# A change to a kernel

A Trainium2 kernel in Tile. Each change is traced through the code before it is run; then its result is given, and at the end why.

## The inputs

From the reference program:

~~~python
D_MODEL = 1024
BATCH = 1
SEQ = 2048
DEPTH = 1
GRID_W = 64
CTX_LEN = 256
N_MIXERS = 3
EPS = 1e-6
D_FF = -(-8 * D_MODEL // (3 * 256)) * 256
D_RNN = (4 * D_MODEL // 3) // 256 * 256
LRU_BLOCK_W = 128
LRU_BLOCKS = D_RNN // LRU_BLOCK_W
LRU_C = 8.0
CONV_W = 4
CONV_LEFT = 2
NA_HEAD_DIM = 64
NA_HEADS = D_MODEL // NA_HEAD_DIM
WIN_ROWS = 8
WIN_COLS = 16
HG_DK = 128
HG_HEADS = D_MODEL // HG_DK
HG_DV = D_MODEL // HG_HEADS
HG_CHUNK = 64
kernel_name = 'hybrid_rglru_natten_hgrn2_prefix_trunk'
_drawn_inputs = setup_inputs
def setup_inputs(seed: int = 0) -> dict:
    key = jax.random.key(seed)
    ks = iter(jax.random.split(key, 32))
    def nrm(shape, scale):
        return scale * jax.random.normal(next(ks), shape, jnp.float32)
    n_a, n_b, n_c = [len(range(kind, DEPTH, N_MIXERS)) for kind in range(N_MIXERS)]
    u = jax.random.uniform(next(ks), (n_a, 2, D_RNN), jnp.float32, 0.9, 0.999)
    s = u ** (1.0 / LRU_C)
    inp = {}
    inp['x'] = nrm((BATCH, SEQ, D_MODEL), 1.0)
    inp['c'] = nrm((BATCH, D_MODEL), 1.0)
    inp['ctx'] = nrm((BATCH, CTX_LEN, D_MODEL), 1.0)
    inp['c_ctx'] = nrm((D_MODEL,), 1.0)
    inp['mod_w'] = nrm((DEPTH, D_MODEL, 6 * D_MODEL), D_MODEL ** -0.5)
    inp['mod_b'] = nrm((DEPTH, 6 * D_MODEL), 0.02)
    inp['norm_mix_g'] = 1.0 + nrm((DEPTH, D_MODEL), 0.02)
    inp['norm_ffn_g'] = 1.0 + nrm((DEPTH, D_MODEL), 0.02)
    inp['ffn_w_gu'] = nrm((DEPTH, D_MODEL, 2 * D_FF), D_MODEL ** -0.5)
    inp['ffn_w_down'] = nrm((DEPTH, D_FF, D_MODEL), D_FF ** -0.5)
    inp['lru_w_in'] = nrm((n_a, D_MODEL, 2 * D_RNN), D_MODEL ** -0.5)
    inp['lru_conv_w'] = nrm((n_a, CONV_W, D_RNN), CONV_W ** -0.5)
    inp['lru_conv_b'] = nrm((n_a, D_RNN), 0.02)
    inp['lru_gate_w'] = nrm((n_a, 2, 2, LRU_BLOCKS, LRU_BLOCK_W, LRU_BLOCK_W), LRU_BLOCK_W ** -0.5)
    inp['lru_gate_b'] = nrm((n_a, 2, 2, D_RNN), 0.02)
    inp['lru_lambda'] = jnp.log(s) - jnp.log1p(-s)
    inp['lru_w_out'] = nrm((n_a, D_RNN, D_MODEL), D_RNN ** -0.5)
    inp['na_w_qkv'] = nrm((n_b, D_MODEL, 3 * D_MODEL), D_MODEL ** -0.5)
    inp['na_q_norm_g'] = 1.0 + nrm((n_b, NA_HEAD_DIM), 0.02)
    inp['na_k_norm_g'] = 1.0 + nrm((n_b, NA_HEAD_DIM), 0.02)
    inp['na_rpb'] = nrm((n_b, NA_HEADS, 2 * WIN_ROWS - 1, 2 * WIN_COLS - 1), 0.05)
    inp['na_w_o'] = nrm((n_b, D_MODEL, D_MODEL), D_MODEL ** -0.5)
    inp['hg_w_in'] = nrm((n_c, D_MODEL, 5 * D_MODEL), D_MODEL ** -0.5)
    inp['hg_lb_logits'] = nrm((DEPTH, D_MODEL), 0.1)
    inp['hg_norm_g'] = 1.0 + nrm((n_c, HG_DV), 0.02)
    inp['hg_w_o'] = nrm((n_c, D_MODEL, D_MODEL), D_MODEL ** -0.5)
    return inp
def setup_inputs(seed=0):
    import zlib
    import numpy as np
    out = dict(_drawn_inputs(seed))
    spreads = {}
    factors = {'ctx': 3.35, 'norm_mix_g': 3.055, 'norm_ffn_g': 8.0, 'lru_gate_b': 8.0}
    for name, (base, spread) in spreads.items():
        noise = np.random.default_rng([zlib.crc32(name.encode()), seed]).standard_normal(out[name].shape)
        drawn = base * np.exp(spread * noise) if base else spread * noise
        out[name] = __import__('jax').numpy.asarray(drawn.astype(out[name].dtype))
    for name, factor in factors.items():
        out[name] = (out[name] * factor).astype(out[name].dtype)
    return out
~~~

## The kernel

This version passes the check below. Parts that the changes do not touch are left out, as marked.

~~~python
import concourse.bass as bass
import concourse.tile as tile
from concourse import mybir
from concourse.masks import make_identity
F32 = mybir.dt.float32
F32R = mybir.dt.float32r
I32 = mybir.dt.int32
AF = mybir.ActivationFunctionType
ALU = mybir.AluOpType
PSUM = bass.MemoryType.PSUM
P = 128
D = 1024
KD = D // P
R = 1280
NB = R // P
FF = 2816
NF = FF // P
T = 2048
C = 512
NC_ = T // C
TC = 256
EPS = 1e-6
LRU_C = 8.0
LD = 10
KIND = dict(r="rec", g="gate", z="z")
ORDER = (
# ... lines 27 to 31 left out
class ByTag:
    def __init__(self, pools, groups):
        self.pool = {t: p for p, g in zip(pools, groups) for t in g}
    def tile(self, shape, dtype, *, tag, **kw):
        return self.pool[tag].tile(shape, dtype, tag=tag, **kw)
class Trunk:
    def __init__(self, tc, io):
        self.tc, self.nc, self.io = tc, tc.nc, io
        self.last_table = self.turn = self.after = None
    def table(self, ins):
        if self.last_table is not None:
            self.behind(ins, self.last_table)
        self.last_table = ins.ins.name
        return ins
    def in_turn(self, ins):
        if self.turn is not None:
            if self.turn:
                self.behind(ins, self.turn)
            self.turn = ins.ins.name
        return ins
    def behind(self, ins, name):
        self.tc.add_manual_dep(
            ins.ins, name, mybir.DependencyInfo(mybir.DependencyClass.NoSync, mybir.DependencyReason.DATA),
            reason="order within a queue")
    def act(self, out, in_, func, bias=0.0, scale=1.0):
        return self.table(self.nc.scalar.activation(out, in_, func, bias=bias, scale=scale))
    def split_w(self, raw, name, eng_h=None, eng_l=None):
        nc = self.nc
        n = raw.shape[-1]
        pool, b = (self.wp, 3) if n == 1024 else (self.te, 2)
        h = pool.tile([P, n], F32R, tag=f"wh{n}", name=f"wh_{name}", bufs=b)
        l = pool.tile([P, n], F32R, tag=f"wl{n}", name=f"wl_{name}", bufs=b)
        if eng_h == "v":
            nc.vector.tensor_copy(h, raw)
        else:
            self.in_turn(nc.scalar.copy(h, raw))
        (eng_l or nc.vector).tensor_tensor(out=l, in0=raw, in1=h.bitcast(F32), op=ALU.subtract)
        return h, l
    def unit(self, src, name, **kw):
        n = src.shape[-1]
        pool, b = (self.wp, 3) if n == 1024 else (self.te, 1)
        with self.tc.high_priority(offset=self.w_off):
            raw = pool.tile([P, n], F32, tag=f"raw{n}", name=f"raw_{name}", bufs=b)
            dma = self.nc.sync.dma_start(raw, src)
            self.last_raw = dma.ins.name
            if self.after:
                self.behind(dma, self.after)
            return self.split_w(raw, name, **kw)
    def mm3(self, ps, w, x, first, last, shared=False):
        mm = self.nc.tensor.matmul
        ins = mm(ps, w[0], x[0], start=first, stop=False, skip_group_check=shared)
        mm(ps, w[0], x[1], start=False, stop=False, skip_group_check=shared)
        mm(ps, w[1], x[0], start=False, stop=last, skip_group_check=shared)
        return ins
    def bank(self, name, n=C):
        t = self.pp.tile([P, C], F32, tag="ps", name=name, bufs=7)
        return t[:, :n]
    def rstd_of(self, ss, name):
        nc = self.nc
        n = ss.shape[-1]
        sm = lambda s, dt=F32: self.sp.tile([P, n], dt, tag=f"rs_{s}{n}", name=f"{name}_{s}", bufs=2)
# ... lines 93 to 97 left out
        for _ in range(3):
# ... lines 99 to 103 left out
    def spread(self, y, name):
        nc = self.nc
        n = y.shape[-1]
        diag = self.sp.tile([P, n, P], F32, tag="diag", name=f"{name}_diag", bufs=1)
        nc.vector.tensor_tensor(
            out=diag, in0=self.ident.unsqueeze(1).broadcast_to((P, n, P)),
            in1=y.unsqueeze(2).broadcast_to((P, n, P)), op=ALU.mult)
        ps = self.bank(f"{name}_bc", n * P)
        nc.tensor.matmul(ps, self.ones, diag.rearrange("p n t -> p (n t)"), start=True, stop=True)
        return ps
    def bc_sbuf(self, ps, name):
        n = ps.shape[-1]
        bc = self.sp.tile([P, C], F32, tag="bc", name=f"bc{name}", bufs=2)[:, :n]
        self.nc.scalar.copy(bc, ps)
        return bc
    def constants(self, first):
        nc, cp, io = self.nc, self.cp, self.io
        self.ident = cp.tile([P, P], F32, name="ident")
        make_identity(nc, self.ident)
        self.ones = cp.tile([P, P], F32, name="ones")
        nc.vector.memset(self.ones, 1.0)
        def load(key, shape):
            t = cp.tile(list(shape), F32, name=f"c_{key}")
            nc.sync.dma_start(t, io[key])
            return t
# ... lines 129 to 133 left out
        self.sc = cp.tile([P, KD, 2], F32, name="silu_c")
        self.act(self.sc, cc, AF.Silu)
        self.mb1 = cp.tile([P, 48], F32, name="mod_b1")
        nc.vector.tensor_scalar_add(self.mb1, self.mod_b, 1.0)
    def constants_rest(self):
        nc, cp, io = self.nc, self.cp, self.io
        def load(key, shape):
            t = cp.tile(list(shape), F32, name=f"c_{key}")
            nc.sync.dma_start(t, io[key])
            return t
        self.conv_w = load("conv_w", (P, NB, 4))
        self.conv_b = load("conv_b", (P, NB))
# ... lines 146 to 148 left out
        self.state = cp.tile([P, 2, NB], F32, name="state")
        self.halo = cp.tile([P, NB, 4], F32, name="halo")
        self.edge = cp.tile([P, NB, 3, 2], F32, name="edge")
    def decay(self):
        nc, cp, lam = self.nc, self.cp, self.lam
        v = nc.vector
        t = lambda s: cp.tile([P, 2 * NB], F32, name=f"sp_{s}")
# ... lines 156 to 171 left out
        self.c_a = cp.tile([P, 2, NB], F32, name="c_a")
        self.c_t = cp.tile([P, 2, NB], F32, name="c_t")
        v.tensor_scalar_mul(self.c_a.rearrange("p d n -> p (d n)"), p, -LRU_C)
        v.tensor_scalar_mul(self.c_t.rearrange("p d n -> p (d n)"), p, 0.5 * LRU_C)
    def mod_first(self):
        nc = self.nc
        self.A = self.cp.tile([P, KD, 2], F32, name="A_mix")
        self.B = self.cp.tile([P, KD, 2], F32, name="B_mix")
        z = self.wp.tile([P, KD, P], F32, tag="raw1024", name="mod_z", bufs=3)
        nc.gpsimd.memset(z, 0.0)
        st = self.te.tile([P, KD, P], F32R, tag="xtok", name="mod_st", bufs=1)
        nc.vector.tensor_copy(z[:, :, 0:2], self.sc)
        nc.vector.tensor_copy(st, z)
        nc.vector.tensor_tensor(out=st[:, :, 2:4], in0=self.sc, in1=st[:, :, 0:2].bitcast(F32), op=ALU.subtract)
        sel = self.cp.tile([P, 2], F32, name="sel")
        nc.vector.tensor_tensor(out=sel, in0=self.ident[:, 0:2], in1=self.ident[:, 2:4], op=ALU.add)
        self.mod_st, self.sel = st, sel
        self.sc_row = self.te.tile([P, D], F32, tag="row", name="silu_row", bufs=1)
# ... lines 190 to 192 left out
    def mod_quarter(self, q):
        nc, st, sel = self.nc, self.mod_st, self.sel
        ps = self.bank(f"ps_mod{q}")
        for k in range(KD):
            raw = self.tp.tile([P, C], F32, tag="i", name=f"raw_modf{q}_{k}", bufs=self.ni)
            self.last_mod = nc.sync.dma_start(raw, self.io["mod_f"][q, k]).ins.name
            tags, bufs = (("a", "a"), self.na) if k % 3 == 0 else (("uh", "ul"), self.nu)
            h, l = (self.te.tile([P, C], F32R, tag=tag, name=f"w{s}_modf{q}_{k}", bufs=bufs)
                    for s, tag in zip("hl", tags))
            nc.scalar.copy(h, raw)
            (nc.gpsimd if k % 3 == 0 else nc.vector).tensor_tensor(out=l, in0=raw, in1=h.bitcast(F32), op=ALU.subtract)
            for w in (h, l):
                nc.tensor.matmul(ps, st[:, k, :], w, start=(k == 0 and w is h), stop=(k == KD - 1 and w is l))
        rows = self.tp.tile([P, C], F32, tag="g", name=f"mod_rows{q}", bufs=2)
        nc.scalar.copy(rows, ps)
        pc = self.pp.tile([P, C], F32, tag="st", name=f"ps_modc{q}", bufs=1)[:, :8].rearrange("p (i s) -> p i s", s=2)
        for i in range(4):
            mm = nc.tensor.matmul(pc[:, i, :], rows[:, i * P : (i + 1) * P], sel,
                                  start=(i == 0), stop=(i == 3), skip_group_check=True)
        self.mod_done = mm.ins.name
        kb, part = (q // 2) * 4, q % 2
        ks = slice(kb, kb + 4)
        wide = lambda t: t.unsqueeze(2).broadcast_to((P, 4, 2))
        if part == 0:
            nc.vector.tensor_tensor(out=self.B[:, ks, :], in0=pc, in1=wide(self.mod_b[:, ks]), op=ALU.add)
        else:
            nc.vector.tensor_tensor(out=self.A[:, ks, :], in0=pc, in1=wide(self.mb1[:, KD + kb : KD + kb + 4]),
                                    op=ALU.add)
            ins = nc.vector.tensor_tensor(out=self.A[:, ks, :], in0=self.A[:, ks, :], in1=wide(self.g_mix[:, ks]),
                                          op=ALU.mult)
            self.scale_done = ins.ins.name
    def mod_rest(self, m):
        nc = self.nc
        if m == 2 * KD:
            self.modv = self.cp.tile([P, 32], F32, name="modv")
        raw = self.wp.tile([P, D], F32, tag="raw1024", name=f"raw_mod{m}", bufs=3)
# ... lines 229 to 235 left out
        if m == 5 * KD - 1:
            self.A2 = self.cp.tile([P, KD], F32, name="A_ffn")
            nc.vector.scalar_tensor_tensor(out=self.A2, in0=self.modv[:, 16:24], scalar=1.0,
                                           in1=self.g_ffn, op0=ALU.add, op1=ALU.mult)
    def norm1_load(self, seg, j):
        t0 = seg * C + j * P
        xt = self.te.tile([P, D], F32, tag="xtok", name=f"xtok{seg}_{j}", bufs=1)
        self.behind(self.nc.sync.dma_start(xt, self.io["x"][t0 : t0 + P]), self.last_raw)
        return xt
    def norm1_stats(self, seg, j, xt):
        nc = self.nc
        n = C // P
        if j == 0:
            self.ss = self.sp.tile([P, n], F32, tag=f"ss{n}", name=f"ss{seg}", bufs=2)
        self.behind(nc.scalar.activation(xt, xt, AF.Square, accum_out=self.ss[:, j : j + 1]), self.last_X)
        return self.rstd_of(self.ss, f"rstd{seg}") if j == n - 1 else None
    def first_loads(self, seg):
# ... lines 253 to 257 left out
        for k in range(0, KD, w):
            if seg < 0:
                t = self.te.tile([P, w, n], F32, tag="u", name=f"xc{k}", bufs=self.nu)
            else:
                t = self.tp.tile([P, w, n], F32, tag="r", name=f"x0_{k}", bufs=self.nr)
# ... lines 263 to 265 left out
    def first_stats(self, xs):
        nc = self.nc
        n0 = TC // P
        ps = self.bank("ss_first", n0 + C // P)
        for s, n, c0 in ((-1, TC, 0), (0, C, n0)):
            acc = self.tp.tile([P, C + 8], F32, tag="X", name=f"acc{s}", bufs=2)[:, :n]
            for k in range(KD):
                sq = acc
                if k:
                    sq = self.tp.tile([P, C], F32, tag="g", name=f"sq{s}_{k}", bufs=2)[:, :n]
# ... lines 276 to 282 left out
        return {-1: y[:, :n0], 0: y[:, n0:]}
    def first_scale(self, xs, bc, after=None):
        for x in xs:
            ins = self.nc.vector.tensor_tensor(out=x, in0=x, in1=bc, op=ALU.mult)
            if after:
                self.behind(ins, after)
    def norm1_apply(self, seg, bc, xs=None, ks=range(KD)):
# ... lines 290 to 293 left out
        for k in ks:
            if xs is None:
                xr = self.te.tile([P, C], F32, tag="xr", name=f"xr{seg}_{k}", bufs=3)
                dma = nc.sync.dma_start(xr, self.io["x_t"][seg][:, k, :])
                if self.after:
                    self.behind(dma, self.after)
            else:
                xr = xs[k]
            a, b = self.A[:, k, s : s + 1], self.B[:, k, s : s + 1]
            if xs is None:
                nc.vector.scalar_tensor_tensor(out=xr, in0=xr, scalar=a, in1=bc, op0=ALU.mult, op1=ALU.mult)
            else:
                nc.vector.tensor_scalar(out=xr, in0=xr, scalar1=a, scalar2=b, op0=ALU.mult, op1=ALU.add)
            if seg < 0:
                hl = self.hp.tile([P, 2, TC], F32R, tag="hx0", name=f"hc{k}", bufs=KD)
                h, l = hl[:, 0, :], hl[:, 1, :]
            else:
                ring = ("hx1", "hx0", "hx1", "hx1")[seg] if k < KD // 2 else ("hx1", "hx1", "hx0", "hx1")[seg]
                bufs = KD if ring == "hx0" else 2 * KD
                h = self.hp.tile([P, C], F32R, tag=ring, name=f"hh{seg}_{k}", bufs=bufs)
                l = self.hp.tile([P, C], F32R, tag=ring, name=f"hl{seg}_{k}", bufs=bufs)
            if xs is None:
                nc.scalar.activation(h, xr, AF.Identity, bias=b, scale=1.0)
                nc.vector.scalar_tensor_tensor(
                    out=l, in0=xr, scalar=b, in1=h.bitcast(F32), op0=ALU.add, op1=ALU.subtract)
            else:
                nc.scalar.copy(h, xr)
                (nc.gpsimd if seg < 0 else nc.vector).tensor_tensor(out=l, in0=xr, in1=h.bitcast(F32), op=ALU.subtract)
            out.append((h, l))
        return out
    def slot(self, tag, seg, n, w, dt=F32):
        if seg >= 0:
            return self.te.tile([P, C + 2], dt, tag=tag, name=f"{tag}{seg}_{n}", bufs=self.nu)[:, :w]
        if n % 2 == 0:
            self.packed[tag] = self.te.tile([P, 2, TC], dt, tag=tag, name=f"{tag}c_{n}", bufs=self.nu)
        return self.packed[tag][:, n % 2]
    def gate_slot(self, tag, seg, n, d, w):
        bufs = dict(r=self.nr, i=self.ni, a=self.na)[tag]
        if seg >= 0:
            return self.tp.tile([P, C + 2], F32, tag=tag, name=f"{tag}{seg}_{n}_{d}", bufs=bufs)[:, :w]
        if d == 0:
            self.packed[tag] = self.tp.tile([P, 2, TC], F32, tag=tag, name=f"{tag}c_{n}", bufs=bufs)
        return self.packed[tag][:, d]
    def u_tiles(self, seg, n, w):
        return (self.slot("u", seg, n, w), self.slot("uh", seg, n, w, F32R), self.slot("ul", seg, n, w, F32R))
    def rec_unit(self, seg, n, w, hx):
        nc = self.nc
        L = TC if seg < 0 else C
        ps = self.bank(f"ps_rec{seg}_{n}", L)
        for k in range(KD):
            ws = slice(k * P, (k + 1) * P)
            mm = self.mm3(ps, (w[0][:, ws], w[1][:, ws]), hx[k], k == 0, k == KD - 1)
            if k == 0 and (seg, n) == (0, 1):
                self.behind(mm, self.mod_done)
        with self.tc.high_priority(offset=150):
            return self.conv(seg, n, ps, L)
    def conv(self, seg, n, ps, L):
        nc = self.nc
        X = self.tp.tile([P, C + 8], F32, tag="X", name=f"X{seg}_{n}", bufs=2)
        if seg <= 0:
            nc.gpsimd.memset(X[:, 0:4], 0.0)
        else:
            nc.gpsimd.tensor_copy(X[:, 0:4], self.halo[:, n, :])
        if seg < 0 or seg == NC_ - 1:
            nc.gpsimd.memset(X[:, 4 + L : 6 + L], 0.0)
        self.last_X = nc.scalar.copy(X[:, 4 : 4 + L], ps).ins.name
        if 0 <= seg < NC_ - 1:
            nc.gpsimd.tensor_copy(self.halo[:, n, :], X[:, C : C + 4])
        j0 = 2 if seg <= 0 else 0
        j1 = TC + 2 if seg < 0 else (C + 2 if seg == NC_ - 1 else C)
        w_ = j1 - j0
        u, uh, ul = self.u_tiles(seg, n, w_)
        nc.vector.tensor_scalar(out=u, in0=X[:, j0:j1], scalar1=self.conv_w[:, n, 0:1],
                                scalar2=self.conv_b[:, n : n + 1], op0=ALU.mult, op1=ALU.add)
        for i in range(1, 4):
            nc.vector.scalar_tensor_tensor(out=u, in0=X[:, j0 + i : j1 + i], scalar=self.conv_w[:, n, i : i + 1],
                                           in1=u, op0=ALU.mult, op1=ALU.add)
        nc.vector.tensor_copy(uh, u)
        nc.vector.tensor_tensor(out=ul, in0=u, in1=uh.bitcast(F32), op=ALU.subtract)
        start = 0 if seg <= 0 else seg * C - 2
        return dict(seg=seg, n=n, u=u, uh=uh, ul=ul, w=w_, start=start)
    def gate_unit(self, seg, n, w, hx, direct=False):
        nc = self.nc
        ps = self.bank(f"ps_gate{seg}_{n}")
        for k in range(KD):
            ws = slice(k * P, (k + 1) * P)
            mm = self.mm3(ps, (w[0][:, ws], w[1][:, ws]), hx[k], k == 0, k == KD - 1)
            if k == 0 and (seg, n) == (0, 0):
                self.behind(mm, self.mod_done)
        if direct:
            g = self.tp.tile([P, C], F32, tag="i", name=f"g{seg}_{n}", bufs=self.ni)
            self.act(g, ps, AF.Gelu_apprx_tanh)
            return g
        g = self.tp.tile([P, C], F32, tag="g", name=f"g{seg}_{n}", bufs=2)
        nc.scalar.copy(g, ps)
        nc.sync.dma_start(self.d_g[n][:, seg * C : (seg + 1) * C], g)
    def z_unit(self, U, gw):
        nc = self.nc
        seg, w, n = U["seg"], U["w"], U["n"]
        U["dirs"] = (0,) if 0 <= seg < NC_ - 1 else (0, 1)
        H = TC + 2
        U["r"], U["i"] = [], []
        for d in range(2):
            r = self.gate_slot("r", seg, n, d, w)
            i = self.gate_slot("i", seg, n, d, w)
            U["r"].append(r)
            U["i"].append(i)
            both = self.bank(f"ps_z{seg}_{n}_{d}t") if w > C or seg < 0 else None
            parts = []
            for q, dst in ((1, i), (0, r)):
                ws = slice((2 * d + q) * P, (2 * d + q + 1) * P)
                wg = (gw[0][:, ws], gw[1][:, ws])
                for a, b in [(0, w)] if w <= C else [(0, H), (H, w)]:
                    if b - a == TC:
                        ps = both[:, (1 - q) * TC : (2 - q) * TC]
                        self.mm3(ps, wg, (U["uh"][:, a:b], U["ul"][:, a:b]), q == 1, q == 0, shared=True)
                    else:
                        ps = self.bank(f"ps_z{seg}_{n}_{d}{q}", b - a)
                        self.mm3(ps, wg, (U["uh"][:, a:b], U["ul"][:, a:b]), True, True)
                    parts.append((dst[:, a:b], ps, q))
            for dst, ps, q in parts:
                self.act(dst, ps, AF.Sigmoid, bias=self.gate_b[:, d, q, n : n + 1])
            nc.gpsimd.tensor_tensor(out=i, in0=i, in1=U["u"], op=ALU.mult)
            s0 = U["start"]
            if d not in U["dirs"]:
                nc.sync.dma_start(self.d_ab[n][:, 0, s0 : s0 + w], r)
                nc.sync.dma_start(self.d_ab[n][:, 1, s0 : s0 + w], i)
            elif d == 1 and seg == NC_ - 1:
                nc.gpsimd.tensor_copy(self.edge[:, n, 0, :], r[:, 0:2])
                nc.gpsimd.tensor_copy(self.edge[:, n, 1, :], i[:, 0:2])
    def a_tables(self, units):
        for U in units:
            n = U["n"]
            U["a"] = []
            for d in U["dirs"]:
                a, r = self.gate_slot("a", U["seg"], n, d, U["w"]), U["r"][d]
                U["a"].append(a)
                self.act(a, r, AF.Exp, scale=self.c_a[:, d, n : n + 1])
                self.act(r, r, AF.Tanh, scale=self.c_t[:, d, n : n + 1])
        for U in units:
            for d in U["dirs"]:
                self.act(U["r"][d], U["r"][d], AF.Sqrt)
    def a_unit(self, U):
        nc = self.nc
        seg, n, w, s0 = U["seg"], U["n"], U["w"], U["start"]
        for d in U["dirs"]:
            a, r, i = U["a"][d], U["r"][d], U["i"][d]
            nc.vector.scalar_tensor_tensor(out=r, in0=a, scalar=1.0, in1=r, op0=ALU.add, op1=ALU.mult)
            nc.vector.tensor_tensor(out=r, in0=r, in1=i, op=ALU.mult)
            step = 1 - 2 * d
            nc.vector.tensor_tensor_scan(out=i[:, ::step], data0=a[:, ::step], data1=r[:, ::step],
                                         initial=0.0 if seg < 0 else self.state[:, d, n : n + 1],
                                         op0=ALU.mult, op1=ALU.add)
        h, hb = U["i"]
        if seg < NC_ - 1:
            nc.gpsimd.tensor_copy(self.state[:, 0, n : n + 1], h[:, w - 1 : w])
        if seg < 0:
            nc.gpsimd.tensor_copy(self.state[:, 1, n : n + 1], hb[:, 0:1])
        elif seg == NC_ - 1:
            nc.gpsimd.tensor_copy(self.edge[:, n, 2, :], h[:, 0:2])
            nc.gpsimd.tensor_copy(self.state[:, 1, n : n + 1], hb[:, 2:3])
            nc.vector.tensor_tensor(out=hb[:, 2:], in0=hb[:, 2:], in1=h[:, 2:], op=ALU.add)
            if n < NB - 4:
                nc.sync.dma_start(self.d_rec[n], hb[:, 2:])
            else:
                self.rec[n] = hb[:, 2:]
        else:
            nc.sync.dma_start(self.d_hf[n][:, s0 : s0 + w], h)
    def sweep1(self):
        nc, io = self.nc, self.io
        self.nu, self.nr, self.ni, self.na = 5, 9, 9, 6
        self.d_g = [self.dp.tile([P, T], F32, name=f"d_g{n}") for n in range(NB)]
        self.d_hf = [self.dp.tile([P, T], F32, name=f"d_hf{n}") for n in range(NB)]
        self.d_ab = [self.dp.tile([P, 2, T], F32, name=f"d_ab{n}") for n in range(NB)]
        self.d_rec = [self.dp.tile([P, C], F32, name=f"d_rec{n}") for n in range(NB)]
        self.d_rg = [[self.dp.tile([P, C], F32, name=f"d_rg{c}_{n}") for n in range(NB)] for c in range(NC_)]
        self.d_x1 = [self.dp.tile([P, KD, C], F32, name=f"d_x1{c}") for c in range(NC_)]
        self.packed, self.rec = {}, {}
        xs = {}
        self.constants(lambda: xs.update({-1: self.first_loads(-1)}))
# ... lines 474 to 485 left out
        ends = {}
        for p in range(NC_):
            sizes = [5, 5] if 0 < p < NC_ - 1 else [3, 3, 2, 2]
            ends[p] = [sum(sizes[: i + 1]) - 1 for i in range(len(sizes))]
            jobs += [(KIND[j[0]], p, int(j[1])) for j in ORDER[p].split()]
        work = [j for j in jobs if j[0] != "z"]
        W, ahead = {}, 0
        def fetch(upto):
            nonlocal ahead
            while ahead < len(work) and ahead <= upto:
                k, p, n = work[ahead]
                W[work[ahead]] = self.unit(io["w_rec" if k == "rec" else "w_gate"][n], f"{k}{p}_{n}",
                                           eng_h="v", eng_l=nc.gpsimd)
                ahead += 1
        self.w_off = 0
        self.after = self.last_mod
        fetch(1)
        self.after = None
        self.mod_quarter(2)
        self.mod_quarter(3)
        hx = {s: self.norm1_apply(s, None, xs[s], low) for s in (-1, 0)}
        for k in high:
            for s in (-1, 0):
                hx[s] += self.norm1_apply(s, None, xs[s], (k,))
        self.after = self.last_mod
        self.constants_rest()
        rest = list(range(2 * KD, 6 * KD))
        spans = (range(1, 9), range(0, 9), range(0, 9), range(0, 6))
        pend = []
        y = None
        for job in jobs:
            kind, p, n = job
# ... lines 518 to 520 left out
            if kind == "rec":
                w = W.pop(job)
                for s in ([-1, 0] if p == 0 else [p]):
                    pend.append(self.rec_unit(s, n, w, hx[s]))
                if p < NC_ - 1 and 2 <= n < 6:
                    y = self.norm1_stats(p + 1, n - 2, xt)
                if p < NC_ - 1 and 1 <= n < 5:
                    xt = self.norm1_load(p + 1, n - 1)
                if p < NC_ - 1 and n == 8 + (p == 0):
                    b = self.bc_sbuf(self.spread(y, f"n1_{p + 1}"), f"n1_{p + 1}")
                    hx[p + 1] = self.norm1_apply(p + 1, b)
                if (p, n) == (0, 2):
                    self.decay()
                if (p, n) == (1, 0):
                    self.after = None
                if n in spans[p]:
                    self.mod_rest(rest.pop(0))
            elif kind == "gate":
                direct = p == NC_ - 1 and n >= NB - 4
                g = self.gate_unit(p, n, W.pop(job), hx[p], direct)
                if direct:
                    self.rg_last(n, g)
                if p == NC_ - 1 and n == 6:
                    self.gelus(range(5))
            else:
                gw = self.unit(io["gate_w"][n], f"gw{p}_{n}", eng_h="v", eng_l=nc.gpsimd)
                units = [U for U in pend if (max(U["seg"], 0), U["n"]) == (p, n)]
                for U in units:
                    self.z_unit(U, gw)
                if n in ends[p]:
                    units = [U for U in pend if (max(U["seg"], 0), U["n"]) <= (p, n)]
                    pend = [U for U in pend if (max(U["seg"], 0), U["n"]) > (p, n)]
                    self.a_tables(units)
                    for U in units:
                        self.a_unit(U)
                if p == NC_ - 1 and n == NB - 1:
                    self.gelus(range(5, NB - 4))
    def gelus(self, ns):
        for n in ns:
            if n < 5:
                tag = ("u", "u", "u", "uh", "ul")[n]
                g = self.te.tile([P, C + 2], F32, tag=tag, name=f"g3_{n}", bufs=self.nu)[:, :C]
            else:
                g = self.te.tile([P, C], F32, tag="xr", name=f"g3_{n}", bufs=3)
            self.nc.sync.dma_start(g, self.d_g[n][:, (NC_ - 1) * C :])
            self.act(g, g, AF.Gelu_apprx_tanh)
            self.rg_last(n, g)
    def temp(self, tags, key, name, two=False):
        tag, bufs = tags[key]
        return self.tp.tile([P, 2, C] if two else [P, C], F32, tag=tag, name=name, bufs=bufs)
    def back_load(self, c, n, tags):
# ... lines 572 to 575 left out
        for k in ("bg", "ba"):
            t[k] = self.hp.tile([P, C], F32, tag="h2", name=f"{k}{c}_{n}", bufs=20)
# ... lines 578 to 584 left out
    def back_tables(self, units, step):
        act = lambda *a, **k: self.in_turn(self.act(*a, **k))
        for n, t in units:
            if step == 0:
                act(t["bg"], t["bg"], AF.Gelu_apprx_tanh)
            elif step == 1:
                act(t["ba"], t["br"], AF.Exp, scale=self.c_a[:, 1, n : n + 1])
                act(t["br"], t["br"], AF.Tanh, scale=self.c_t[:, 1, n : n + 1])
            else:
                act(t["br"], t["br"], AF.Sqrt)
    def back(self, c, units):
        nc = self.nc
        for n, t in units:
# ... lines 598 to 603 left out
            if c > 0:
                nc.vector.tensor_copy(st, i[:, 0:1])
            nc.vector.tensor_tensor(out=hf, in0=hf, in1=i, op=ALU.add)
            nc.vector.tensor_tensor(out=hf, in0=hf, in1=g, op=ALU.mult)
            nc.sync.dma_start(self.d_rg[c][n], hf)
    def rg_last(self, n, g):
        nc = self.nc
        t = self.rec.get(n)
        if t is None:
            t = self.te.tile([P, C], F32, tag="xr", name=f"rec_{n}", bufs=3)
            nc.sync.dma_start(t, self.d_rec[n])
        nc.vector.tensor_tensor(out=g, in0=t, in1=g, op=ALU.mult)
        nc.sync.dma_start(self.d_rg[NC_ - 1][n], g)
    def rg_parts(self, c, tags):
        nc = self.nc
        rg = []
        if c == NC_ - 1:
            pool, tag, bufs = self.aa, "act", 20
        else:
            pool, tag, bufs = self.hp, "h2", 20
        part = lambda n, s: pool.tile([P, C], F32R, tag=tag, name=f"rg{s}{c}_{n}", bufs=bufs)
        for n in range(NB):
            raw = self.temp(tags, "rgr", f"rgr{c}_{n}")
            nc.sync.dma_start(raw, self.d_rg[c][n])
            h, l = part(n, "h"), part(n, "l")
            if c == NC_ - 1 and n < 4:
                nc.gpsimd.tensor_copy(h, raw)
                nc.gpsimd.tensor_tensor(out=l, in0=raw, in1=h.bitcast(F32), op=ALU.subtract)
            else:
                nc.scalar.copy(h, raw)
                nc.vector.tensor_tensor(out=l, in0=raw, in1=h.bitcast(F32), op=ALU.subtract)
            rg.append((h, l))
        return rg
    def x1_of(self, c, d, ps, ts, acc, tags):
        nc = self.nc
        n = ts.stop - ts.start
        x1 = self.temp(tags, "x1", f"x1_{c}_{d}_{ts.start}")[:, :n]
        nc.sync.dma_start(x1, self.io["x_t"][c][:, d, ts])
        nc.vector.scalar_tensor_tensor(out=x1, in0=ps, scalar=self.modv[:, d : d + 1], in1=x1,
                                       op0=ALU.mult, op1=ALU.add)
        nc.sync.dma_start(self.d_x1[c][:, d, ts], x1)
        self.square_sum(c, d, x1, acc, tags)
    def square_sum(self, c, d, x1, acc, tags):
        nc = self.nc
        n = x1.shape[-1]
        if d == 0:
            nc.scalar.activation(acc, x1, AF.Square)
        else:
            sq = self.temp(tags, "sq", f"sq{c}_{d}")[:, :n]
            nc.scalar.activation(sq, x1, AF.Square)
            nc.vector.tensor_tensor(out=acc, in0=acc, in1=sq, op=ALU.add)
    def rstd_cols(self, acc, name):
        nc = self.nc
        n = acc.shape[-1] // P
        ps = self.pp.tile([P, C], F32, tag="st", name=f"ss_ps{name}", bufs=1)[:, :n]
        for j in range(n):
            nc.tensor.matmul(ps[:, j : j + 1], acc[:, j * P : (j + 1) * P], self.ones[:, :1],
                             start=(j == 0), stop=(j == n - 1), skip_group_check=True)
        return self.rstd_of(ps, f"rstd2_{name}")
    def bc_of(self, y, name):
        return self.bc_sbuf(self.spread(y, f"n2_{name}"), name)
    def w_out(self, c, rg, tags):
        acc = self.temp(tags, "acc", f"acc{c}")
        for dg in range(2):
            ps = [self.bank(f"ps_wo{c}_{dg}{i}") for i in range(4)]
            for np_ in range(NB // 2):
                w = self.unit(self.io["w_out"][dg, np_], f"wo{c}_{dg}{np_}")
                for i in range(4):
                    for j in range(2):
                        n = 2 * np_ + j
                        ws = slice(j * C + i * P, j * C + (i + 1) * P)
                        self.mm3(ps[i], (w[0][:, ws], w[1][:, ws]), rg[n], n == 0, n == NB - 1)
            for i in range(4):
                self.x1_of(c, 4 * dg + i, ps[i], slice(0, C), acc, tags)
        return acc
    def w_out_halves(self, c, rg, tags, beside):
        nc = self.nc
        H = C // 2
        both = self.temp(tags, "acc", f"acc{c}")
        for t in range(2):
            ts = slice(t * H, (t + 1) * H)
            acc = both[:, ts]
            ps = [self.bank(f"ps_wo{c}_{t}{i}") for i in range(4)]
            for np_ in range(NB // 2):
                ws2 = [self.unit(self.io["w_out"][dg, np_], f"wo{c}_{t}{dg}{np_}",
                                 eng_h="v" if t == np_ == 0 else None,
                                 eng_l=nc.gpsimd if dg == 0 and (t or np_) else nc.vector)
                       for dg in range(2)]
                for d in range(KD):
                    for j in range(2):
                        n = 2 * np_ + j
                        w = ws2[d // 4]
                        ws = slice(j * C + (d % 4) * P, j * C + (d % 4 + 1) * P)
                        self.mm3(ps[d // 2][:, (d % 2) * H : (d % 2 + 1) * H], (w[0][:, ws], w[1][:, ws]),
                                 (rg[n][0][:, ts], rg[n][1][:, ts]), n == 0 and d % 2 == 0,
                                 n == NB - 1 and d % 2 == 1, shared=True)
                beside(t, np_)
            hi = self.tc.high_priority(offset=400)
            hi.__enter__()
            for i in range(KD // 2):
                two = self.temp(tags, "x1" if i < 3 else "ld", f"x1_{c}_{i}_{t}")[:, :].rearrange("p (d t) -> p d t", d=2)
                self.behind(nc.sync.dma_start(two, self.io["x_t"][c][:, 2 * i : 2 * i + 2, ts]), self.last_raw)
                for e in range(2):
                    d, x1 = 2 * i + e, two[:, e, :]
                    nc.vector.scalar_tensor_tensor(out=x1, in0=ps[i][:, e * H : (e + 1) * H],
                                                   scalar=self.modv[:, d : d + 1], in1=x1,
                                                   op0=ALU.mult, op1=ALU.add)
                    self.square_sum(c, d, x1, acc, tags)
                nc.sync.dma_start(self.d_x1[c][:, 2 * i : 2 * i + 2, ts], two)
            hi.__exit__(None, None, None)
            yield acc
    def norm2(self, c, k, h, l, ts, bc, tag="x1", bufs=None):
        nc = self.nc
        n = ts.stop - ts.start
        x1 = self.tp.tile([P, C], F32, tag=tag, name=f"x1n_{c}_{k}_{ts.start}", bufs=bufs or self.nx)[:, :n]
        nc.sync.dma_start(x1, self.d_x1[c][:, k, ts])
        nc.vector.scalar_tensor_tensor(out=x1, in0=x1, scalar=self.A2[:, k : k + 1], in1=bc,
                                       op0=ALU.mult, op1=ALU.mult)
        b = self.modv[:, 8 + k : 9 + k]
        nc.scalar.activation(h[:, ts], x1, AF.Identity, bias=b, scale=1.0)
        nc.vector.scalar_tensor_tensor(out=l[:, ts], in0=x1, scalar=b, in1=h[:, ts].bitcast(F32),
                                       op0=ALU.add, op1=ALU.subtract)
    def h2_tiles(self, c, k):
        return tuple(self.hp.tile([P, C], F32R, tag="h2", name=f"h2{s}{c}_{k}", bufs=20) for s in "hl")
    def up_mm(self, c, f, ab, ps, h2, t=None):
        w = self.unit(self.io["gu"][f, ab], f"gu{c}_{f}_{ab}_{t}",
                      eng_l=self.nc.gpsimd if t is not None and (ab or f or t) else None)
        ts = slice(0, C) if t is None else slice(t * C // 2, (t + 1) * C // 2)
        for k in range(KD):
            ws = slice(k * P, (k + 1) * P)
            self.mm3(ps[:, ts], (w[0][:, ws], w[1][:, ws]), (h2[k][0][:, ts], h2[k][1][:, ts]),
                     k == 0 and t != 1, k == KD - 1 and t != 0, shared=t is not None)
    def up_act(self, c, f, ps):
        nc = self.nc
        s = self.tp.tile([P, C], F32, tag="silu", name=f"silu{c}_{f}", bufs=2)
        self.act(s, ps[0], AF.Silu)
        nc.vector.tensor_tensor(out=s, in0=ps[1], in1=s, op=ALU.mult)
        pool, bufs = (self.aa, 20) if f < 10 else (self.ab, 24)
        h = pool.tile([P, C], F32R, tag="act", name=f"ah{c}_{f}", bufs=bufs)
        l = pool.tile([P, C], F32R, tag="act", name=f"al{c}_{f}", bufs=bufs)
        nc.scalar.copy(h, s)
        nc.vector.tensor_tensor(out=l, in0=s, in1=h.bitcast(F32), op=ALU.subtract)
        return h, l
    def ffn_up(self, c, h2, after, second_half=None):
        out, split = [], 0
        if second_half:
            split = 3
            ps = [[self.bank(f"ps_gu{c}_{f}_{ab}") for ab in range(2)] for f in range(split)]
            for t in range(2):
                for f in range(split):
# ... lines 754 to 765 left out
    def ffn_down(self, c, a, after=None):
        nc, io = self.nc, self.io
        for dg in range(2):
# ... lines 769 to 778 left out
            for i in range(4):
                d = 4 * dg + i
                tag, bufs = ("x1", self.nx) if c else ("ld", LD)
                x1 = self.tp.tile([P, C], F32, tag=tag, name=f"x1o_{c}_{d}", bufs=bufs)
# ... lines 783 to 786 left out
    def sweep2(self):
# ... lines 788 to 793 left out
        H = C // 2
        half = []
        def beside_out(t, np_):
            if t == 1 and np_ == 1:
                half.append(self.bc_of(self.rstd_cols(half[0], f"{top}_0"), f"{top}_0"))
            if t == 1 and np_ >= 2:
                for k in range(3 * (np_ - 2), min(3 * (np_ - 1), KD)):
                    self.norm2(top, k, *h2[k], slice(0, H), half[1], "ld", LD)
# ... lines 802 to 804 left out
        def second_half(f):
            if f == 1:
                with self.tc.high_priority(offset=400):
                    half.append(self.rstd_cols(acc1, f"{top}_1"))
            elif f == 2:
                with self.tc.high_priority(offset=400):
                    bc1 = self.spread(half[-1], f"n2_{top}_1")
                    for k in range(KD):
                        self.norm2(top, k, *h2[k], slice(H, C), bc1, "ld", LD)
        for c in range(top, -1, -1):
            def beside_up(f, c=c):
                if c == top:
                    for m, f0 in enumerate((3, 7, 10, 14, 17)):
                        ns = (2 * m, 2 * m + 1)
                        if f == f0:
                            for n in ns:
                                loads[n] = self.back_load(c - 1, n, T2)
                        if f == f0 + 2:
                            units = [(n, loads.pop(n)) for n in ns]
                            for step in range(3):
                                self.back_tables(units, step)
                            self.back(c - 1, units)
            a = self.ffn_up(c, h2, beside_up, second_half if c == top else None)
            if c > 0:
                acc = self.w_out(c - 1, self.rg_parts(c - 1, T2), T2)
                h2, bc = [], []
            def beside_down(dg, fp, c=c):
                if c > 1:
                    s = dg * (NF // 2) + fp
# ... lines 834 to 852 left out
    def run(self):
        tc = self.tc
        with (
            tc.tile_pool(name="cp", bufs=1) as self.cp,
            tc.tile_pool(name="sp", bufs=2) as self.sp,
            tc.tile_pool(name="dp", bufs=1, space=bass.MemoryType.DRAM) as self.dp,
            tc.tile_pool(name="pp", bufs=1, space=PSUM) as self.pp,
            tc.tile_pool(name="wp", bufs=3) as self.wp,
        ):
            with (
                tc.tile_pool(name="s1a", bufs=1) as pa,
                tc.tile_pool(name="s1b", bufs=1) as pb,
                tc.tile_pool(name="s1c", bufs=1) as pc,
                tc.tile_pool(name="s1d", bufs=1) as pd,
# ... lines 867 to 871 left out
            with (
                tc.tile_pool(name="actb", bufs=1, reuse_waits="tile") as self.ab,
                tc.tile_pool(name="h2", bufs=1, reuse_waits="tile") as self.hp,
                tc.tile_pool(name="t2", bufs=1, reuse_waits="tile") as self.tp,
                tc.tile_pool(name="acta", bufs=1, reuse_waits="tile") as self.aa,
# ... lines 877 to 879 left out
def kernel(**inputs):
# ... lines 881 to 889 left out
    gu = v["ffn_w_gu"][0]
    def wrow(a):
        m = a.shape[0] // P
        return a.reshape(m // 2, 2, P, 2, C).transpose(3, 0, 2, 1, 4).reshape(2, m // 2, P, 2 * C)
# ... lines 894 to 916 left out
    io = {k: nc.dram_tensor(f"in_{k}", a.shape, F32, kind="ExternalInput").ap() for k, a in arrays.items()}
    io["out"] = nc.dram_tensor("out_t", (NC_, P, KD, C), F32, kind="ExternalOutput").ap()
# ... lines 919 to 924 left out
~~~

## The check

Each version is built for the chip and then run in the instruction-level simulator with its race detector on. The run must end, and the outputs must be finite and agree with the reference within bounds. A version can fail by a data race, a semaphore race, a deadlock, NaN or inf, wrong values, a read of memory that it has not written, or a refusal by the build. The simulator fills memory that was never written with NaN and refuses most reads of bytes that still belong to an earlier tile. Tile gives a tile its slot at its first write; tiles of one tag take their slots in the order in which the code first writes them, while other ready work may be reordered; a deadlock over slots is found when the kernel is built. The race detector takes semaphore waits and drains, with what follows from them, as order. Queue order serves between TensorE's matmuls and transposes, except in the row-tile case below; on another engine it does not order a compute instruction's write after an earlier compute instruction's read, whatever the distance. It also counts as data races, when nothing orders them, two engines on one PSUM bank and 32-partition quadrant, reads included; two matmuls from different row tiles of one tiling mode into one bank and quadrant; and two Pool instructions in which different Q7 cores both read or both write the same 16 partitions, the cores being counted from each operand's start partition. A wait on an engine's compute instruction covers its earlier compute instructions. Most reads of SBUF or PSUM bytes last written under another tensor's name are refused, padding included.

## Change 1, to the kernel above

~~~diff
--- before.py
+++ after.py
@@ -200,7 +200,7 @@
             h, l = (self.te.tile([P, C], F32R, tag=tag, name=f"w{s}_modf{q}_{k}", bufs=bufs)
                     for s, tag in zip("hl", tags))
             nc.scalar.copy(h, raw)
-            (nc.gpsimd if k % 3 == 0 else nc.vector).tensor_tensor(out=l, in0=raw, in1=h.bitcast(F32), op=ALU.subtract)
+            nc.vector.tensor_tensor(out=l, in0=raw, in1=h.bitcast(F32), op=ALU.subtract)
             for w in (h, l):
                 nc.tensor.matmul(ps, st[:, k, :], w, start=(k == 0 and w is h), stop=(k == KD - 1 and w is l))
         rows = self.tp.tile([P, C], F32, tag="g", name=f"mod_rows{q}", bufs=2)
@@ -318,14 +318,14 @@
                     out=l, in0=xr, scalar=b, in1=h.bitcast(F32), op0=ALU.add, op1=ALU.subtract)
             else:
                 nc.scalar.copy(h, xr)
-                (nc.gpsimd if seg < 0 else nc.vector).tensor_tensor(out=l, in0=xr, in1=h.bitcast(F32), op=ALU.subtract)
+                nc.vector.tensor_tensor(out=l, in0=xr, in1=h.bitcast(F32), op=ALU.subtract)
             out.append((h, l))
         return out
-    def slot(self, tag, seg, n, w, dt=F32):
+    def slot(self, tag, seg, n, dt=F32):
         if seg >= 0:
-            return self.te.tile([P, C + 2], dt, tag=tag, name=f"{tag}{seg}_{n}", bufs=self.nu)[:, :w]
+            return self.te.tile([P, C + 8], dt, tag=tag, name=f"{tag}{seg}_{n}", bufs=self.nu)
         if n % 2 == 0:
-            self.packed[tag] = self.te.tile([P, 2, TC], dt, tag=tag, name=f"{tag}c_{n}", bufs=self.nu)
+            self.packed[tag] = self.te.tile([P, 2, TC + 4], dt, tag=tag, name=f"{tag}c_{n}", bufs=self.nu)
         return self.packed[tag][:, n % 2]
     def gate_slot(self, tag, seg, n, d, w):
         bufs = dict(r=self.nr, i=self.ni, a=self.na)[tag]
@@ -334,8 +334,8 @@
         if d == 0:
             self.packed[tag] = self.tp.tile([P, 2, TC], F32, tag=tag, name=f"{tag}c_{n}", bufs=bufs)
         return self.packed[tag][:, d]
-    def u_tiles(self, seg, n, w):
-        return (self.slot("u", seg, n, w), self.slot("uh", seg, n, w, F32R), self.slot("ul", seg, n, w, F32R))
+    def u_tiles(self, seg, n):
+        return (self.slot("u", seg, n), self.slot("uh", seg, n, F32R), self.slot("ul", seg, n, F32R))
     def rec_unit(self, seg, n, w, hx):
         nc = self.nc
         L = TC if seg < 0 else C
@@ -349,27 +349,25 @@
             return self.conv(seg, n, ps, L)
     def conv(self, seg, n, ps, L):
         nc = self.nc
-        X = self.tp.tile([P, C + 8], F32, tag="X", name=f"X{seg}_{n}", bufs=2)
+        u, uh, ul = self.u_tiles(seg, n)
+        cw, cb = self.conv_w[:, n], self.conv_b[:, n : n + 1]
+        v = nc.vector
         if seg <= 0:
-            nc.gpsimd.memset(X[:, 0:4], 0.0)
+            v.tensor_scalar(out=u[:, 0:4], in0=self.ones[:, 0:4], scalar1=cb, scalar2=None, op0=ALU.mult)
         else:
-            nc.gpsimd.tensor_copy(X[:, 0:4], self.halo[:, n, :])
-        if seg < 0 or seg == NC_ - 1:
-            nc.gpsimd.memset(X[:, 4 + L : 6 + L], 0.0)
-        self.last_X = nc.scalar.copy(X[:, 4 : 4 + L], ps).ins.name
+            v.tensor_copy(u[:, 0:4], self.halo[:, n, :])
+        self.last_X = nc.scalar.activation(u[:, 4 : 4 + L], ps, AF.Identity, bias=cb, scale=cw[:, 0:1]).ins.name
+        for i in range(1, 4):
+            part = u[:, 4 - i : 4 - i + L]
+            v.scalar_tensor_tensor(out=part, in0=ps, scalar=cw[:, i : i + 1], in1=part, op0=ALU.mult, op1=ALU.add)
         if 0 <= seg < NC_ - 1:
-            nc.gpsimd.tensor_copy(self.halo[:, n, :], X[:, C : C + 4])
+            v.tensor_copy(self.halo[:, n, :], u[:, C : C + 4])
         j0 = 2 if seg <= 0 else 0
         j1 = TC + 2 if seg < 0 else (C + 2 if seg == NC_ - 1 else C)
         w_ = j1 - j0
-        u, uh, ul = self.u_tiles(seg, n, w_)
-        nc.vector.tensor_scalar(out=u, in0=X[:, j0:j1], scalar1=self.conv_w[:, n, 0:1],
-                                scalar2=self.conv_b[:, n : n + 1], op0=ALU.mult, op1=ALU.add)
-        for i in range(1, 4):
-            nc.vector.scalar_tensor_tensor(out=u, in0=X[:, j0 + i : j1 + i], scalar=self.conv_w[:, n, i : i + 1],
-                                           in1=u, op0=ALU.mult, op1=ALU.add)
-        nc.vector.tensor_copy(uh, u)
-        nc.vector.tensor_tensor(out=ul, in0=u, in1=uh.bitcast(F32), op=ALU.subtract)
+        u, uh, ul = u[:, j0:j1], uh[:, :w_], ul[:, :w_]
+        nc.scalar.copy(uh, u)
+        v.tensor_tensor(out=ul, in0=u, in1=uh.bitcast(F32), op=ALU.subtract)
         start = 0 if seg <= 0 else seg * C - 2
         return dict(seg=seg, n=n, u=u, uh=uh, ul=ul, w=w_, start=start)
     def gate_unit(self, seg, n, w, hx, direct=False):
@@ -413,14 +411,14 @@
                     parts.append((dst[:, a:b], ps, q))
             for dst, ps, q in parts:
                 self.act(dst, ps, AF.Sigmoid, bias=self.gate_b[:, d, q, n : n + 1])
-            nc.gpsimd.tensor_tensor(out=i, in0=i, in1=U["u"], op=ALU.mult)
+            nc.vector.tensor_tensor(out=i, in0=i, in1=U["u"], op=ALU.mult)
             s0 = U["start"]
             if d not in U["dirs"]:
                 nc.sync.dma_start(self.d_ab[n][:, 0, s0 : s0 + w], r)
                 nc.sync.dma_start(self.d_ab[n][:, 1, s0 : s0 + w], i)
             elif d == 1 and seg == NC_ - 1:
-                nc.gpsimd.tensor_copy(self.edge[:, n, 0, :], r[:, 0:2])
-                nc.gpsimd.tensor_copy(self.edge[:, n, 1, :], i[:, 0:2])
+                nc.vector.tensor_copy(self.edge[:, n, 0, :], r[:, 0:2])
+                nc.vector.tensor_copy(self.edge[:, n, 1, :], i[:, 0:2])
     def a_tables(self, units):
         for U in units:
             n = U["n"]
@@ -446,12 +444,12 @@
                                          op0=ALU.mult, op1=ALU.add)
         h, hb = U["i"]
         if seg < NC_ - 1:
-            nc.gpsimd.tensor_copy(self.state[:, 0, n : n + 1], h[:, w - 1 : w])
+            nc.vector.tensor_copy(self.state[:, 0, n : n + 1], h[:, w - 1 : w])
         if seg < 0:
-            nc.gpsimd.tensor_copy(self.state[:, 1, n : n + 1], hb[:, 0:1])
+            nc.vector.tensor_copy(self.state[:, 1, n : n + 1], hb[:, 0:1])
         elif seg == NC_ - 1:
-            nc.gpsimd.tensor_copy(self.edge[:, n, 2, :], h[:, 0:2])
-            nc.gpsimd.tensor_copy(self.state[:, 1, n : n + 1], hb[:, 2:3])
+            nc.vector.tensor_copy(self.edge[:, n, 2, :], h[:, 0:2])
+            nc.vector.tensor_copy(self.state[:, 1, n : n + 1], hb[:, 2:3])
             nc.vector.tensor_tensor(out=hb[:, 2:], in0=hb[:, 2:], in1=h[:, 2:], op=ALU.add)
             if n < NB - 4:
                 nc.sync.dma_start(self.d_rec[n], hb[:, 2:])
@@ -495,7 +493,7 @@
             while ahead < len(work) and ahead <= upto:
                 k, p, n = work[ahead]
                 W[work[ahead]] = self.unit(io["w_rec" if k == "rec" else "w_gate"][n], f"{k}{p}_{n}",
-                                           eng_h="v", eng_l=nc.gpsimd)
+                                           eng_h=None)
                 ahead += 1
         self.w_off = 0
         self.after = self.last_mod
@@ -543,7 +541,7 @@
                 if p == NC_ - 1 and n == 6:
                     self.gelus(range(5))
             else:
-                gw = self.unit(io["gate_w"][n], f"gw{p}_{n}", eng_h="v", eng_l=nc.gpsimd)
+                gw = self.unit(io["gate_w"][n], f"gw{p}_{n}", eng_h=None)
                 units = [U for U in pend if (max(U["seg"], 0), U["n"]) == (p, n)]
                 for U in units:
                     self.z_unit(U, gw)
@@ -626,12 +624,8 @@
             raw = self.temp(tags, "rgr", f"rgr{c}_{n}")
             nc.sync.dma_start(raw, self.d_rg[c][n])
             h, l = part(n, "h"), part(n, "l")
-            if c == NC_ - 1 and n < 4:
-                nc.gpsimd.tensor_copy(h, raw)
-                nc.gpsimd.tensor_tensor(out=l, in0=raw, in1=h.bitcast(F32), op=ALU.subtract)
-            else:
-                nc.scalar.copy(h, raw)
-                nc.vector.tensor_tensor(out=l, in0=raw, in1=h.bitcast(F32), op=ALU.subtract)
+            nc.scalar.copy(h, raw)
+            nc.vector.tensor_tensor(out=l, in0=raw, in1=h.bitcast(F32), op=ALU.subtract)
             rg.append((h, l))
         return rg
     def x1_of(self, c, d, ps, ts, acc, tags):
@@ -686,8 +680,7 @@
             ps = [self.bank(f"ps_wo{c}_{t}{i}") for i in range(4)]
             for np_ in range(NB // 2):
                 ws2 = [self.unit(self.io["w_out"][dg, np_], f"wo{c}_{t}{dg}{np_}",
-                                 eng_h="v" if t == np_ == 0 else None,
-                                 eng_l=nc.gpsimd if dg == 0 and (t or np_) else nc.vector)
+                                 eng_h="v" if t == np_ == 0 else None)
                        for dg in range(2)]
                 for d in range(KD):
                     for j in range(2):
@@ -726,8 +719,7 @@
     def h2_tiles(self, c, k):
         return tuple(self.hp.tile([P, C], F32R, tag="h2", name=f"h2{s}{c}_{k}", bufs=20) for s in "hl")
     def up_mm(self, c, f, ab, ps, h2, t=None):
-        w = self.unit(self.io["gu"][f, ab], f"gu{c}_{f}_{ab}_{t}",
-                      eng_l=self.nc.gpsimd if t is not None and (ab or f or t) else None)
+        w = self.unit(self.io["gu"][f, ab], f"gu{c}_{f}_{ab}_{t}",)
         ts = slice(0, C) if t is None else slice(t * C // 2, (t + 1) * C // 2)
         for k in range(KD):
             ws = slice(k * P, (k + 1) * P)
~~~

### Trace

1. Hunks, in order.
 - `mod_quarter`: the `l` subtract is always on VectorE (tags `a`, `uh`, `ul`).
 - `norm1_apply`: the `l` subtract is always on VectorE (`hx0`).
 - `slot`/`u_tiles`: shapes become `[P, C + 8]` and `[P, 2, TC + 4]`, full width returned.
 - `conv`: `X` is removed. Partial sums are built in `u` from PSUM, and `halo` holds partial sums. `uh` is written by ScalarE.
 - `z_unit`, `a_unit`: the product with `u` and the `edge` and `state` copies move to VectorE.
 - `fetch`, `gw`: `h` moves to ScalarE, `l` to VectorE.
 - `rg_parts`, `w_out_halves`, `up_mm`: the Pool work moves to ScalarE or VectorE.

2. Subtracts in `mod_quarter` and `norm1_apply`. Operands are SBUF fp32 tiles starting at partition 0, legal on VectorE. `h` is produced by `nc.scalar.copy` just before, a tracked dependence. These close.

3. Sizes. Old `u` tiles: 514*4 = 2056 B, padded to a multiple of 32 as 2080. New: 520*4 = 2080, and the packed form 2*260*4 = 2080. Growth is nil. `gelus` takes `[P, C + 2]` of tag `u`, which fits. Tag `X` remains in use by `first_stats` at C+8.

4. Is the convolution the same function? The old form was u'[p] = b + sum over i of w_i*X[p+i], with X[4:4+L] = ps. So ps contributes through w_i to positions 4-i to 4-i+L-1, which is `u[:, 4 - i : 4 - i + L]`.
 - Tap 0 is the activation on `u[:, 4 : 4 + L]` with bias `cb` and scale `cw[:, 0:1]`. The Trainium skill gives func(scale*in + bias) with [P,1] pointers, so this is w0*ps + b.
 - For seg = -1 or 0, `u[:, 0:4]` is ones*cb. The old X[0:4] was zero, so the bias alone is right.
 - Trip i=1 touches 3..L+2, i=2 touches 2..L+1, i=3 touches 1..L.

5. Does the halo carry the bias twice or lose a tap? After segment 0, u[512] = b + w0*X[512] + w1*X[513] + w2*X[514] + w3*X[515], already complete. u[515] = b + w0*X[515] only. u[513] and u[514] lack one and two taps. Segment 1 takes these as u[0:4], then adds w1*ps[0] to u[3], w2*ps[0:2] to u[2:4] and w3*ps[0:3] to u[1:4]. The activation starts at column 4 and does not overwrite them. The bias is counted once and every tap once.

6. Ends. For seg -1, columns 2..257 are taken. Columns 256 and 257 lack taps beyond the input, matching the old zero fill. Seg 0 takes 2..511 (510 columns), segs 1 and 2 take 0..511, and seg 3 takes 0..513. The written range is 0..L+3 (259 or 515), inside 260 and 520. Each column is written before its first read: 0..3 by VectorE, the rest by ScalarE, and `halo` reads 512..515. `uh[:, :w_]` and `ul[:, :w_]` are fully written over what the matmuls read. No NaN or foreign bytes are read.

7. Legality in `conv`. `scalar_tensor_tensor` has `in0=ps` in PSUM and `in1=part` in SBUF: one PSUM tensor input, within the limit the Trainium skill gives for VectorE, and the same operand form as `x1_of`. All outputs are SBUF. `tensor_scalar` with `scalar2=None` carries one operation and an fp32 pointer. `self.ones` is set in `constants`, and `conv_w` and `conv_b` in `constants_rest`, called before the job loop. F32R output from a ScalarE copy is already the form in `split_w`.

8. Two engines on one PSUM bank: ScalarE reads `ps` and VectorE reads it three times. Could they meet? Trip i=1 reads `u[:, 3 : 3 + L]`, which includes column 4 written by the activation. It therefore waits for the activation to complete, and trips 2 and 3 follow by their own overlap on `u`. Within one tile, as here `ps`, Tile also serializes accesses of two engines to one bank. The next matmul tile in that bank waits for all these readers. Closed.

9. Write after read on VectorE: `halo` is read into u[0:4] and later overwritten. The overwrite reads columns 512..515, written by the activation and by the later taps, so it waits on trip i=1 or later. Trip 1 reads column 3, so it waits on the copy that read `halo`. The chain is semaphores rather than queue order.

10. `a_unit`: the `state` write reads `h` or `hb`, so it waits for the scan that took the old `state`. For seg 3, the copy of `hb[:, 2:3]` is followed by the add that writes `hb[:, 2:]`, both on VectorE now. Queue order alone would not serve. These are accesses to one tile without a critical section, and Tile records write-after-read dependences and inserts the waits, so this closes by its tracking. `edge` sections 0, 1 and 2 are disjoint.

11. Deadlock: a `ps` bank is now held until a `u` slot is free, where `X` used to free it. `u` has 5 slots. In pass 0, n=0..2 needs packed c_0, c_2 and three segment tiles, exactly 5, and `ends` starts with 3 units. The slot count and the order of first writes are as before. If a rec unit runs ahead of an earlier z, it holds one of 7 banks. z at seg 3 asks for `both` plus two separate banks (258 columns each) per direction, so three, and earlier z banks drain through the sigmoids. The decisive `ORDER` lines are left out, so the exact lead is not countable.

12. `norm1_stats` puts its Square behind `last_X`, which now may wait for a `u` slot. That slot is freed by the product with `U["u"]` in `z_unit`. z needs `gw`, `uh`, `ul`, banks and gate slots, none of which needs `xtok` or the Square. The edge is queue order within ScalarE, and other ready work can be placed first. No cycle appears in the printed lines.

13. `fetch` and `gw` with `eng_h=None`: the copy goes through `in_turn`, which adds nothing while `self.turn` is None and otherwise chains copies in code order. `eng_l` falls to `nc.vector`. Tags and buffer counts stay. The weights' ScalarE copy is outside the `table` chain.

14. `rg_parts`, `w_out_halves`, `up_mm`: values and tiles are the same, with legal SBUF operands. The `act` tag has 20 slots for ten pairs. The trailing comma in the `self.unit` call is valid Python. Where `self.turn` is set is left out. The `rg_parts` copies are not placed in that chain.

15. Weighing. The arithmetic is equivalent, every column is written before its read, and no space is added. The riskiest access is VectorE reading `ps` beside ScalarE, closed by `in1=part` overlapping the activation's output. The remaining doubt is a slot cycle through the bank held while `u` is awaited, with `ORDER` unseen. The forecast is a pass.

Verdict before the run: it passes the check (chance of passing: 80 in 100).

### Result

The version passed the check. It also gave the right result on a Trainium2 chip.

## Why change 1 passed

A near version read memory that it had not written, or went out of bounds:

~~~text
RuntimeError: Attempt to read data for sbuf tensor uc_0_749 (id: 198) accessed memory that's partially uninitialized
~~~

From that version to this one:

~~~diff
--- before.py
+++ after.py
@@ -354,5 +354,5 @@
         v = nc.vector
         if seg <= 0:
-            v.tensor_scalar(out=u[:, 2:4], in0=self.ones[:, 0:2], scalar1=cb, scalar2=None, op0=ALU.mult)
+            v.tensor_scalar(out=u[:, 0:4], in0=self.ones[:, 0:4], scalar1=cb, scalar2=None, op0=ALU.mult)
         else:
             v.tensor_copy(u[:, 0:4], self.halo[:, n, :])
~~~

The change builds the convolution in place in `u`, so taps i=1, 2 and 3 each read `u` before rewriting it. The easiest break is the left edge where `seg <= 0`. With `part = u[:, 4 - i : 4 - i + L]`, the taps read from columns 3, 2 and 1 for i=1, 2, 3, while the activation writes only from column 4. The passing line `v.tensor_scalar(out=u[:, 0:4], ...)` fills columns 0 to 3 with the bias first.

The near version filled `u[:, 2:4]`, leaving column 1 unwritten when tap i=3 takes `in1=part`. The message names `uc_0_749`; by `name=f"{tag}c_{n}"` that is the packed context tile for n=0, `seg` -1. It does not name the instruction, but in the printed code tap i=3 is the only one that reads column 1 of `u` when `seg <= 0`. Column 1 lies outside the returned slice (`j0` is 2), yet the instruction still reads it. Column 0 is not read for these segments. The deciding rule comes from the check's statement and the message: a VectorE instruction may not read unwritten memory, even for a result later discarded.

On the PSUM side, tap i=1 overlaps the activation's output at column 4, so VectorE's reads of `ps` follow ScalarE's. Later segments get all four columns from `halo`.

The trace in hindsight. The forecast was right. Steps 4 and 6 decided the left edge: tap i=3 touches "1..L", and columns 0 to 3 are written first. Step 15 nevertheless ranked the PSUM reads as the riskiest access.

Step 6 is false in "Columns 256 and 257 lack taps beyond the input". With L=256 the data occupies columns 4 to 259; column 256 uses 256 to 259 and lacks none. Only column 257 lacks one tap, which would need column 260.

Step 11 rested partly on the left-out `ORDER`; the pass settles its slot-cycle doubt for this build. Step 14 left open where `self.turn` is set; the printed lines only start it at None, so it is switched on, if at all, on left-out lines.

To carry over. When a convolution is changed to accumulate taps in place, list the columns each tap reads as well as writes, and check that an earlier instruction wrote every one, including edge columns the returned slice discards.
